# Transformer block with two-branch attention, gates and squared-ReLU feed-forward

A Trainium2 kernel in raw Bass, and a series of changes to it. Each change is traced through the code, then its result is given.

The kernel streams the weights as numbered slabs: 18 for queries, keys and values, 16 for gates, 8 for branches, 8 for the output, then the feed-forward slabs in eight chunks. Each slab except the down slabs from `G_DOWN` on is loaded into `w_raw`, copied by Scalar (the second half of slab 0 by Pool) to `w_hi` and completed by Pool or Vector as the remainder `w_lo`, so that PE can add several float32r products per tile. The projections rotate over five PSUM banks through `acc(g)`. An attention loop of 32 steps of two units each interleaves scores, softmax, transposes and value products with the gate slabs. The engines run separate instruction streams, ordered only by semaphore counts such as `slab_done`, `pre_ready`, `acc_read` and `w_lo_ready`.

## The inputs

The reference program's inputs, by name, type and shape:

~~~text
x: float32 [1, 512, 1024]
rel_bias: float32 [32, 16]
g_mix: float32 [1, 1024]
w_in: float32 [1, 1024, 4352]
b_gate: float32 [1, 2048]
q_norm_a: float32 [1, 64]
k_norm_a: float32 [1, 64]
q_norm_b: float32 [1, 64]
k_norm_b: float32 [1, 64]
sinks: float32 [1, 8]
w_branch_a: float32 [1, 512, 1024]
w_branch_b: float32 [1, 512, 1024]
w_out: float32 [1, 1024, 1024]
g_ffn: float32 [1, 1024]
w_ff1: float32 [1, 1024, 4096]
w_ff2: float32 [1, 4096, 1024]
~~~

## The kernel

This version passes the check below. Parts that the changes do not touch are left out, as marked.

~~~python
import numpy as np
import concourse.bass as bass
from concourse import mybir
from contextlib import ExitStack
D, S, HD, DFF = 1024, 512, 64, 4096
P = 128
KT = D // P
QT = S // P
NBUCKET, MAXDIST, WINDOW = 32, 2048, 128
EPS = 1e-6
MASK = -1e30
NH = 16
N_QKV, N_GATE, N_BRANCH, N_OUT = 18, 16, 8, 8
G_GATE = N_QKV
G_BRANCH = G_GATE + N_GATE
G_OUT = G_BRANCH + N_BRANCH
G_FF = G_OUT + N_OUT
CHUNKS, TILES = 8, 4
N_FF = CHUNKS * TILES
G_DOWN = G_FF + N_FF
N_SLABS = G_DOWN + N_FF
LATE = G_BRANCH + 2
AHEAD = 7
RAW, WS = 4, 2
FIRST = 4
WARM_UP = 10
N_VA = 4
QKV_KIND = ["va"] * N_VA + ["k", "q", "q", "q", "q"] + ["k", "q"] * 4 + ["v"]
QKV_TILE = [None] * N_VA + [0, 1, 2, 3, 4] + [5, 9, 6, 10, 7, 11, 8, 12] + [0]
FIRST_A = 9
Y_B, Y_A = 1, 9
C_MIX, C_FFN, C_BGATE, C_NORM, C_SINK, N_PAR = 0, 8, 16, 32, 36, 44
T_A, T_B, N_TAB = 0, 640, 1024
B11, B12, B21, B22 = range(4)
PRODUCTS = 7
X_BANK, Z_BANK, Y_BANK = 0, 2, 4
BANK_OF = [X_BANK, Z_BANK, Y_BANK, X_BANK, Z_BANK, Y_BANK, Z_BANK]
READ_LAST = [3, 6, 5, 0, 1, 2, 4]
OPENS = (0, 1, 2)
SUM_OF = [None, 1, 3, 0, 3, 1, 2]
SLOT = [0, 1, 2, 3, 0, 1, 2]
FREED_BY = [4, 5, 6, 3, 0, 1, 2]
LAST_FREED_BY = [4, None, None, 3, 5, 6, 0]
U_ORDER = [0, 4, 1, 2, 3, 5, 6]
LAST_UNITS = [0, 3, 1, 2, 4, 5, 6]
LAST_HALF = 7
T_UNITS, B_UNITS = (1, 2, 4, 6), (0, 3, 5)
LAST_T_UNITS, LAST_B_UNITS = (1, 6), (0, 2, 3, 4, 5)
STEPS = 4 * NH // 2
def norm_column(slab):
    return C_NORM + (0 if slab < FIRST_A else 2) + (QKV_KIND[slab] == "q")
def build(nc, x_t, slabs, params, table, onehot, tab_dram, out):
    F32, R = mybir.dt.float32, mybir.dt.float32r
    ALU, ACT = mybir.AluOpType, mybir.ActivationFunctionType
    ctx = ExitStack()
    with ctx:
        def sb(name, shape, dt):
            return ctx.enter_context(nc.sbuf_tensor(name, shape, dt))
        def two(name, shape):
            at = nc.sbuf_base
            first = sb(name, shape, R)
            return first, nc.alloc_sbuf_tensor_at(name + "_again", shape, F32, offset=at)
        def sem(name):
            return ctx.enter_context(nc.semaphore(name))
        w_raw = sb("w_raw", [P, RAW, D], F32)
        w_hi, w_lo = sb("w_hi", [P, WS, D], R), sb("w_lo", [P, WS, D], R)
        x_hi, x_hi_again = two("x_hi", [P, KT, S])
        x_lo, x_lo_again = two("x_lo", [P, KT, S])
        qk_hi, qk_hi_again = two("qk_hi", [P, 13, S])
        qk_lo, qk_lo_again = two("qk_lo", [P, 13, S])
        v_parts = sb("v_parts", [P, 5, D], R)
        vb_parts = v_parts[:, 0, :].rearrange("p (r a d) -> p r a d", r=QT, a=4)
# ... lines 73 to 91 left out
        bank = [ctx.enter_context(nc.psum_tensor(f"bank{i}", [P, 512], F32)) for i in range(8)]
# ... lines 93 to 111 left out
        def flat(block):
            return block.rearrange("p a n -> p (a n)")
# ... lines 114 to 124 left out
        def w_slot(k, c):
            return last_hi[k] if isinstance(c, int) and c == CHUNKS - 1 and k in (1, 2) else None
        def unit_at(k, c):
            if isinstance(c, int) and c == CHUNKS - 1:
                return last_from[k], last_hi[k], last_lo[k]
            return unit_from[k], unit_hi[SLOT[k]], unit_lo[SLOT[k]]
        u_raw = probs
        def u_block(row, part):
            return u_raw[:, row:row + 3:2, S // 2 * part:S // 2 * (part + 1)]
        def halves(tile):
            return tile.rearrange("p (a n) -> p a n", a=2)
# ... lines 136 to 147 left out
        tab_stored = sem("tab_stored")
        bias_arrived = [sem(f"bias_arrived{i}") for i in range(4)]
        out_stored = sem("out_stored")
        const_ready, ident_ready = sem("const_ready"), sem("ident_ready")
        par_ready = sem("par_ready")
        w_hi_ready, w_lo_ready = sem("w_hi_ready"), sem("w_lo_ready")
        slab_done = sem("slab_done")
        acc_read = sem("acc_read")
        x_hi_ready, x_lo_ready = sem("x_hi_ready"), sem("x_lo_ready")
        xsq_ready, xsum_ready = sem("xsq_ready"), sem("xsum_ready")
        va_hi_ready, va_lo_ready = sem("va_hi_ready"), sem("va_lo_ready")
        r_col_ready = sem("r_col_ready")
        xsum_hi_ready, xsum_lo_ready = sem("xsum_hi_ready"), sem("xsum_lo_ready")
# ... lines 161 to 187 left out
        b_arrived = [sem(f"b_arrived{i}") for i in range(4)]
        t_ready, t_lo_ready, b_lo_ready = sem("t_ready"), sem("t_lo_ready"), sem("b_lo_ready")
        unit_hi_ready = sem("unit_hi_ready")
        product_done, sum_read = sem("product_done"), sem("sum_read")
        rest_sum_ready, half_done = sem("rest_sum_ready"), sem("half_done")
        out_ready = sem("out_ready")
        def qk_count(slab):
            return sum(kind in "qk" for kind in QKV_KIND[:slab])
        def v_count(slab):
            return sum(kind == "v" for kind in QKV_KIND[:slab])
        def read(g):
            return g - N_QKV + 1
        def acc(g):
            return bank[(0, 1, 2, 6, 7)[g % 5]]
        def is_v(g):
            return QKV_KIND[g] == "v"
        N_QK, N_V = qk_count(N_QKV), v_count(N_QKV)
        LAST_Q, LAST_V = N_QKV - 2, N_QKV - 1
        def ss_bank(n):
            return bank[3 + n % 2] if n < N_QK - 1 else acc(LAST_Q - 2)
        def va_tile(r):
            return acc(r)[:, :].rearrange("p (h d) -> p h d", h=2 * N_VA)
        def key_tiles(i, qt):
            nk = min(2, qt + 1) if i < 8 else qt + 1
            return qt + 1 - nk, nk
        HEADS = [slice(0, HD), slice(HD, P)]
        def units(step):
            p, qt = step // QT, QT - 1 - step % QT
            return [(2 * step + e, 2 * p + e, e, qt) for e in range(2)]
        def slot(u):
            return u % 4
        def query_columns(qt, count=1):
            return slice(P * (QT - qt - count), P * (QT - qt))
        def bias_columns(i, n):
            return slice((2 * P if i < 8 else S) - n, 2 * P if i < 8 else S)
        def key_columns(i, qt):
            k0, nk = key_tiles(i, qt)
            return slice(P * k0, P * (k0 + nk))
        SCORE_GROUPS = [(0, 1), (2, 3), (4, 5, 6), (7, 8, 9), (10, 11, 12), (13, 14, 15)]
# ... lines 227 to 229 left out
        def score_group(step):
            return next(group for group in SCORE_GROUPS if step in group)
        def score_width(step):
            _, i, _, qt = units(step)[0]
            return P * key_tiles(i, qt)[1]
# ... lines 235 to 246 left out
        def score_pairs(group):
            own = [at for at in group if at != third(group)]
            extra = [at for at in group if at == third(group)]
            return list(zip(extra + own, (extra + own)[::-1] if extra else own))
        def q_tile(i):
            return (1 + i // 2) if i < 8 else (Y_A + i // 2 - 4)
        def k_tile(i):
            return 0 if i < 8 else 5 + i // 2 - 4
        def y_tile(p):
            return (Y_B + p) if p < 4 else (Y_A + p - 4)
        def gate_bank(j):
            return bank[0] if j else bank[6]
        def branch_banks(n):
            return (bank[3], bank[1]) if n % 2 else (bank[0], bank[4])
        def y_bank(e):
            return bank[2] if e else bank[7]
        def y_part(i):
            return store[0:HD, 14 + i % 2, :] if i < NH - 4 else bias_m[0:HD, i % 2, :]
        def unit_count(k, c):
            order = LAST_UNITS if isinstance(c, int) and c == CHUNKS - 1 else range(PRODUCTS)
            return c * PRODUCTS + (list(order).index(k) + 1)
        def u_count(k, c):
            return c * PRODUCTS + (U_ORDER.index(k) + 1)
        def product_count(k, m, c):
            return c * (2 * PRODUCTS) + (2 * PRODUCTS + 2 * k + m + 1)
        def freed_count(k, c):
            by = (LAST_FREED_BY if isinstance(c, int) and c == CHUNKS - 1 else FREED_BY)[k]
            return product_count(by, 1, c) - (2 * PRODUCTS if by >= k else 0)
        def sum_at(k, m):
            return common[m] if k == 0 else sums[SUM_OF[k]][m]
        def tokens(j, m):
            return m + 2 * (j // 2)
        HALVES = [slice(0, S // 2), slice(S // 2, S)]
        def factor(j, m):
            t = tokens(j, m)
            return r2[:, t:t + 1]
        def load_first(engine, g):
            engine.dma_start(w_raw[:, g, 0:FIRST * P], slabs[g][:, 0:FIRST * P]).then_inc(first_arrived[g], 16)
        def load_rest(engine, g):
            engine.dma_start(w_raw[:, g, FIRST * P:D], slabs[g][:, FIRST * P:D]).then_inc(arrived[g], 16)
        block = ctx.enter_context(nc.Block())
        @block.sync
        def _(sp):
            def load_slab(g):
                if g >= RAW:
                    if g < RAW + 2:
                        sp.wait_ge(first_ready, g - RAW + 1)
                        sp.wait_ge(rest_ready, g - RAW + 1)
                    else:
                        sp.wait_ge(w_lo_ready, g - RAW)
                sp.dma_start(w_raw[:, g % RAW, :], slabs[g]).then_inc(arrived[g % RAW], 16)
            def load_bias(i):
                if i >= 4:
                    sp.wait_ge(max_ready, 8 * (i // 2 - 1))
                else:
                    sp.wait_ge(tab_stored, 16)
                at, n = (T_B, 2 * P) if i < 8 else (T_A, S)
                src = bass.AP(tensor=tab_dram.tensor, offset=i * N_TAB + at, ap=[[1, P], [1, n]])
                sp.dma_start(bias_m[:, i % 4, 0:n], src).then_inc(bias_arrived[i % 4], 16)
            sp.dma_start(par[:, :], params).then_inc(par_arrived, 16)
            for k in range(KT):
                if k == 4:
                    load_first(sp, 1)
                    load_rest(sp, 1)
                sp.dma_start(store[:, k, :], x_t[k]).then_inc(x_arrived[k], 16)
            sp.dma_start(hot, onehot).then_inc(tab_arrived, 16)
            sp.dma_start(tabw[0:NBUCKET, :], table).then_inc(tab_arrived, 16)
            def load_down(b, src):
                sp.dma_start(raw_b[b], src).then_inc(b_arrived[b], 16)
            def slab_of(c, g):
                if isinstance(c, int):
                    return slabs[c * TILES + g]
                at = sp.snap(c * TILES + g)
                return slabs[bass.ds(at, 1)].rearrange("a p n -> (a p) n")
            for g in range(2, G_FF + AHEAD):
# ... lines 322 to 330 left out
                if G_BRANCH + 6 <= g < G_OUT + 6:
                    n = g - G_BRANCH - 6
                    sp.wait_ge(acc_read, read(G_BRANCH + n))
                    sp.dma_start(store[:, n, :], x_t[n]).then_inc(x2_arrived[n], 16)
                if G_OUT + 5 <= g < G_OUT + 9:
                    if g == G_OUT + 5:
                        sp.wait_ge(max_ready, 2 * STEPS)
                        sp.wait_ge(slab_done, G_OUT)
                    b = (B11, B12, B22, B21)[g - G_OUT - 5]
                    load_down(b, slabs[G_DOWN + b])
                load_slab(g)
            def load_up(j, c):
                src = slab_of(c, G_FF + j)
                sp.wait_ge(w_lo_ready, c * TILES + (G_FF + j - RAW))
                sp.dma_start(w_raw[:, (G_FF + j) % RAW, :], src).then_inc(arrived[(G_FF + j) % RAW], 16)
            def reload(b, done, count, c):
                src = slab_of(c, G_DOWN + TILES + b)
                sp.wait_ge(done, count)
                load_down(b, src)
            def loads(c, ups):
# ... lines 351 to 359 left out
            def store_part(count, j, m, part):
                sp.wait_ge(out_ready, count)
                at = slice(S * (j % 2) + part.start, S * (j % 2) + part.stop)
                sp.dma_start(out[tokens(j, m)][:, at], sums[j][m][:, part]).then_inc(out_stored, 16)
# ... lines 364 to 369 left out
        def _(pool):
# ... lines 371 to 378 left out
            def split_lo(g, count):
                pool.wait_ge(w_hi_ready, count)
                pool.tensor_tensor(w_lo[:, g % WS, :], w_raw[:, g % RAW, :],
                                   w_hi[:, g % WS, :].bitcast(F32), ALU.subtract).then_inc(w_lo_ready, 1)
            def qk_split_lo(g):
                t, n = QKV_TILE[g], qk_count(g)
                pool.wait_ge(qk_hi_ready, n + 1)
                pool.tensor_tensor(qk_lo[:, t, :], pre[n % 2], qk_hi[:, t, :].bitcast(F32),
                                   ALU.subtract).then_inc(qk_lo_ready, 1)
            def normalise(step):
                for u, i, e, qt in units(step):
                    n = P * key_tiles(i, qt)[1]
                    pool.wait_ge(rec_ready, step + 1)
                    pool.tensor_scalar(probs[:, u % 4, 0:n], probs[:, u % 4, 0:n], rec[:, u % 8:u % 8 + 1], 1.0,
                                       ALU.mult, ALU.mult).then_inc(probs_ready, 1)
            def y_lo(p):
                pool.wait_ge(y_hi_ready, p + 1)
                pool.tensor_tensor(qk_lo[:, y_tile(p), :], y_both[:, :], qk_hi[:, y_tile(p), :].bitcast(F32),
                                   ALU.subtract).then_inc(y_lo_ready, 1)
            pool.wait_ge(w_lo_ready, 3)
            for s in range(4, G_GATE + 2):
                if s == 5:
                    pool.wait_ge(r_col_ready, 1)
                split_lo(s, s + 3)
                if s - 4 >= N_VA:
                    qk_split_lo(s - 4)
            for step in range(STEPS + 1):
                if step >= 1:
                    normalise(step - 1)
# ... lines 408 to 410 left out
                    s = G_GATE + 2 + (step - 3) // 2
                    split_lo(s, s + 3)
                if step >= 8 and step % 4 == 0:
                    y_lo(step // 4 - 2)
            split_lo(G_BRANCH + 1, G_BRANCH + 4)
            split_lo(LATE + 1, LATE + 4)
            for g in range(LATE + 2, G_FF + 3):
                split_lo(g, g + 3)
            def up_lo(j, c):
                split_lo(G_FF + j, c * TILES + (G_FF + j + 3))
            def down_lo(k, c):
                from_, high, low = unit_at(k, c)
                pool.wait_ge(unit_hi_ready, unit_count(k, c))
                pool.tensor_tensor(low, from_, high.bitcast(F32), ALU.subtract).then_inc(b_lo_ready, 1)
            def chunk_lows(c):
                down_lo(0, c)
# ... lines 427 to 432 left out
            def last_lows(c):
                down_lo(0, c)
                up_lo(3, c)
                pool.wait_ge(s_ready, c * 4 + 4)
                down_lo(2, c)
                pool.wait_ge(u_lo_ready, u_count(2, c))
                down_lo(3, c)
                down_lo(4, c)
                pool.wait_ge(u_lo_ready, u_count(3, c))
                down_lo(5, c)
            with pool.Fori(0, CHUNKS - 1) as c:
                chunk_lows(c)
            last_lows(CHUNKS - 1)
        @block.scalar
        def _(act):
            def split_hi(g, c=0):
                act.wait_ge(arrived[g % RAW], 16 * (g // RAW + 1) + c * (16 * TILES // RAW))
                if g >= WS:
                    act.wait_ge(slab_done, c * TILES + (g - WS + 1))
                act.activation(w_hi[:, g % WS, :], w_raw[:, g % RAW, :], ACT.Copy).then_inc(w_hi_ready, 1)
            def hi_part(g, part, loaded):
                act.wait_ge(loaded, 16)
                act.activation(w_hi[:, g, part], w_raw[:, g, part], ACT.Copy).then_inc(w_hi_ready, 1)
            load_first(act, 0)
            act.preload_act_table_set("natural_log_exp_and_others")
# ... lines 458 to 481 left out
            def power(out_, square, in_, ready, count):
                act.activation(out_, in_, ACT.Ln).then_inc(ready, 1)
                act.wait_ge(ready, count - 2)
                act.activation(out_, out_, ACT.Exp, scale=-0.5).then_inc(ready, 1)
                act.wait_ge(ready, count - 1)
                act.activation(square, out_, ACT.Square).then_inc(ready, 1)
            def qkv_hi(g):
                n, t = qk_count(g), QKV_TILE[g]
                act.wait_ge(pre_ready, n + 1)
                if t in hot_tile:
                    act.wait_ge(tab_done, 2)
                act.activation(qk_hi[:, t, :], pre[n % 2], ACT.Copy).then_inc(qk_hi_ready, 1)
            def v_hi(g):
                act.wait_ge(vt_done, v_count(g) + 1)
                act.activation(vb_parts[:, :, 0::2, :],
                               bank[5][:, :].rearrange("p (t e d) -> p t e d", t=QT, e=2),
                               ACT.Copy).then_inc(v_hi_ready, 1)
            def qkv_root(g):
                n = qk_count(g)
                act.wait_ge(ss_read, n + 1)
                if n >= 2:
                    act.wait_ge(fix_ready, 2 * (n - 1))
                power(root[n % 2], root_sq[n % 2], mean_sq[n % 2], root_ready, 3 * n + 3)
            def va_hi(r):
                act.wait_ge(slab_done, N_VA)
                act.wait_ge(r_col_ready, r + 1)
                act.activation(va_hi_part[r], va_tile(r), ACT.Copy,
                               scale=r_col[:, r:r + 1]).then_inc(va_hi_ready, 1)
            split_hi(3)
            split_hi(4)
            act.wait_ge(ms_ready, 1)
            power(r_root, r_root_sq, r_inv_sq, r_root_ready, 3)
# ... lines 514 to 516 left out
            def table_hi():
                act.wait_ge(tab_arrived, 32)
                act.wait_ge(const_ready, 3)
                act.activation(tabw_hi, tabw, ACT.Copy).then_inc(tabw_hi_ready, 1)
                for h in range(2):
                    act.activation(hot_r[h], hot[:, S * h:S * h + S], ACT.Copy).then_inc(hot_ready, 1)
            for g in range(N_VA, N_QKV):
                split_hi(g + 2)
# ... lines 525 to 562 left out
            def y_hi(p):
                act.wait_ge(y_sum_ready, 2 * p + 2)
                act.activation(qk_hi[:, y_tile(p), :], y_both[:, :], ACT.Copy).then_inc(y_hi_ready, 1)
# ... lines 566 to 594 left out
            def x1_rows_copy(n):
                act.wait_ge(x1t_done, n + 1)
                act.activation(x1_rows[:, :, P * n:P * n + P], bank[n % 5][:, :].rearrange("p (t n) -> p t n", t=QT),
                               ACT.Copy).then_inc(x1_rows_ready, 1)
# ... lines 599 to 605 left out
            def relu(j, c):
                act.wait_ge(slab_done, c * TILES + (G_FF + j + 1))
                act.activation(u_raw[:, j % TILES, :], bank[7 - j % 2][:, :], ACT.Relu).then_inc(relu_ready, 1)
            def square(j, c):
                act.wait_ge(relu_ready, c * TILES + (j + 1))
                u = u_raw[:, j % TILES, :]
                act.activation(u, u, ACT.Square).then_inc(u_ready, 1)
            def down_hi(k, c):
                from_, high, _ = unit_at(k, c)
                if k in T_UNITS:
                    act.wait_ge(t_ready, c * 4 + {1: 2, 2: 1, 4: 3, 6: 4}[k])
                else:
                    act.wait_ge(b_arrived[{0: B11, 3: B21, 5: B22}[k]], c * 16 + 16)
                if high is w_slot(k, c):
                    act.wait_ge(slab_done, c * TILES + (G_FF + k + 2))
                else:
                    act.wait_ge(product_done, freed_count(k, c))
                act.activation(high, from_, ACT.Copy).then_inc(unit_hi_ready, 1)
            def u_part_hi(k, c):
                if k in (1, 2, 4, 5):
                    act.wait_ge(s_ready, c * 4 + {4: 1, 2: 2, 1: 3, 5: 4}[k])
                else:
                    act.wait_ge(u_ready, c * TILES + (3 if k == 0 else 4))
                act.activation(halves(x_hi[:, k, :]), u_from[k], ACT.Copy).then_inc(u_hi_ready, 1)
            def mean_squares(t):
                act.activation(flat(store[:, 2 * t:2 * t + 2, :]), x1_rows[:, t, :], ACT.Square,
                               accum_out=ms2[:, t:t + 1]).then_inc(ms2_ready, 1)
            def chunk(c, first=False):
                down_hi(0, c)
                down_hi(1, c)
                down_hi(2, c)
                relu(1, c)
                split_hi(G_FF + 3, c)
                square(1, c)
                if first:
                    act.wait_ge(x1_rows_ready, KT)
                    mean_squares(0)
                    mean_squares(1)
                down_hi(3, c)
                relu(2, c)
                split_hi(G_FF + 4, c)
                square(2, c)
                u_part_hi(0, c)
                u_part_hi(4, c)
                if first:
                    mean_squares(2)
                    mean_squares(3)
                relu(3, c)
                square(3, c)
                for k in U_ORDER[2:]:
                    u_part_hi(k, c)
                split_hi(G_FF + 5, c)
                split_hi(G_FF + 6, c)
                down_hi(4, c)
                act.wait_ge(u_lo_ready, c * PRODUCTS + PRODUCTS)
                relu(4, c)
                square(4, c)
                down_hi(5, c)
                down_hi(6, c)
            def last_chunk(c):
                down_hi(0, c)
                relu(1, c)
                split_hi(G_FF + 3, c)
                square(1, c)
                down_hi(3, c)
                relu(2, c)
                square(2, c)
                u_part_hi(0, c)
                down_hi(1, c)
                u_part_hi(4, c)
# ... lines 676 to 694 left out
        def _(dve):
# ... lines 696 to 732 left out
            def split_lo(g, lots):
                dve.wait_ge(w_hi_ready, g + 3)
                dve.tensor_tensor(w_lo[:, g % WS, :], w_raw[:, g % RAW, :],
                                  w_hi[:, g % WS, :].bitcast(F32), ALU.subtract).then_inc(w_lo_ready, lots)
# ... lines 737 to 749 left out
            def refine(out_, root_, square, x, ready, count):
# ... lines 751 to 753 left out
                dve.scalar_tensor_tensor(out=out_, in0=out_, scalar=1.5, in1=root_, op0=ALU.add,
                                         op1=ALU.mult).then_inc(ready, 1)
            def qk_split_squares(g):
                n = qk_count(g)
# ... lines 758 to 760 left out
                dve.tensor_tensor(sq_lo[n % 2], sq[n % 2], sq_hi[n % 2].bitcast(F32),
                                  ALU.subtract).then_inc(sq_lo_ready, 1)
            def x_mean_square():
                dve.wait_ge(ms_done, 1)
                dve.tensor_scalar(r_inv_sq, bank[5][:, :], EPS, None, ALU.add).then_inc(ms_ready, 1)
                dve.wait_ge(r_root_ready, 3)
                refine(r_all[:, :], r_root, r_root_sq, r_inv_sq, r_ready, 2)
                dve.wait_ge(ident_ready, 2)
                dve.wait_ge(r_ready, 2)
                dve.wait_ge(xsum_lo_ready, 1)
            def r_column(r):
                if r:
                    dve.wait_ge(r_col_ready, r)
                dve.tensor_tensor_reduce(out=diagonal, in0=r_all[:, P * r:P * r + P], in1=ident[:, :], scale=1.0,
                                         scalar=0.0, op0=ALU.mult, op1=ALU.add,
                                         accum_out=r_col[:, r:r + 1]).then_inc(r_col_ready, 1)
            def va_lo(r):
                dve.wait_ge(va_hi_ready, r + 1)
                dve.scalar_tensor_tensor(out=va_lo_part[r], in0=va_tile(r), scalar=r_col[:, r:r + 1],
                                         in1=va_hi_part[r].bitcast(F32), op0=ALU.mult,
                                         op1=ALU.subtract).then_inc(va_lo_ready, 1)
            def qk_mean(g):
                n = qk_count(g)
# ... lines 784 to 786 left out
                dve.scalar_tensor_tensor(out=mean_sq[n % 2], in0=r_inv_sq, scalar=EPS, in1=ss_bank(n)[:, :],
                                         op0=ALU.mult, op1=ALU.add).then_inc(ss_read, 1)
            def qk_norm(g):
                n = qk_count(g)
                dve.wait_ge(root_ready, 3 * n + 3)
                if n:
                    dve.wait_ge(pre_ready, n)
                refine(fix, root[n % 2], root_sq[n % 2], mean_sq[n % 2], fix_ready, 2 * n + 2)
                dve.wait_ge(fix_ready, 2 * n + 2)
                if n >= 2:
                    dve.wait_ge(qk_lo_ready, n - 1)
                dve.wait_ge(par_ready, 2)
                c = norm_column(g)
                to = pre[n % 2][:, ::-1] if QKV_KIND[g] == "q" else pre[n % 2]
                dve.scalar_tensor_tensor(out=to, in0=acc(g)[:, :], scalar=par[:, c:c + 1],
                                         in1=fix, op0=ALU.mult, op1=ALU.mult).then_inc(pre_ready, 1)
            def v_scale(g):
# ... lines 804 to 806 left out
                if n:
                    dve.wait_ge(vt_done, n)
                dve.tensor_tensor(pre_v, acc(g)[:, :], r_all[:, :], ALU.mult).then_inc(pre_v_ready, 1)
            def v_split_lo(g):
                t = QKV_TILE[g]
                dve.wait_ge(v_hi_ready, v_count(g) + 1)
                dve.tensor_tensor(vb_parts[:, :, 1::2, :],
                                  bank[5][:, :].rearrange("p (t e d) -> p t e d", t=QT, e=2),
                                  vb_parts[:, :, 0::2, :].bitcast(F32),
                                  ALU.subtract).then_inc(v_lo_ready, 1)
            def table_half(h):
                dve.wait_ge(tab_done, h + 1)
                dve.tensor_copy(tab[:, S * h:S * h + S], bank[5][0:NH, :]).then_inc(tab_copied, 1)
            x_mean_square()
            r_column(0)
            va_lo(0)
            for r in range(1, QT):
                r_column(r)
            for r in range(1, QT):
                va_lo(r)
            for g in range(N_VA, N_QKV):
                if g in (10, 11):
                    table_half(g - 10)
                if g == 8:
                    dve.wait_ge(tabw_hi_ready, 1)
                    dve.tensor_tensor(tabw_lo, tabw, tabw_hi.bitcast(F32), ALU.subtract).then_inc(tabw_lo_ready, 1)
                if not is_v(g):
                    qk_split_squares(g)
# ... lines 835 to 840 left out
            def scores_max(u, i, e, qt):
                n = P * key_tiles(i, qt)[1]
                step = u // 2
                dve.wait_ge(scores_done, 2 * (score_group(step)[-1] + 1))
                if qt == QT - 1:
                    dve.wait_ge(bias_arrived[i % 4], 16 * (i // 4 + 1))
                if u >= 4:
                    dve.wait_ge(pt_done, u - 3)
                dve.tensor_tensor_reduce(
                    out=probs[:, u % 4, 0:n], in0=scores_at(step, e), in1=bias_m[:, i % 4, bias_columns(i, n)],
                    scale=-1.0, scalar=par[:, C_SINK + i:C_SINK + i + 1] if i < 8 else 3e38,
                    op0=ALU.add, op1=ALU.min, accum_out=neg[:, u % 8:u % 8 + 1]).then_inc(max_ready, 1)
            def reciprocals(step):
                dve.wait_ge(exp_ready, 2 * step + 2)
                c = 2 * step % 8
                dve.reciprocal(rec[:, c:c + 2], den[:, c:c + 2]).then_inc(rec_ready, 1)
            def probs_t_lo(u, i, e, qt):
                keys = key_columns(i, qt)
                dve.wait_ge(pt_hi_ready, u + 1)
                dve.tensor_tensor(pt_lo[:, slot(u), keys], bank[5 + e][:, keys], pt_hi[:, slot(u), keys].bitcast(F32),
                                  ALU.subtract).then_inc(pt_lo_ready, 1)
            def gate_scale(j):
                dve.wait_ge(slab_done, G_GATE + j + 1)
                dve.tensor_tensor(store[:, j, :], gate_bank(j)[:, :], r_all[:, :],
                                  ALU.mult).then_inc(acc_read, 1)
            def y_sums(p):
                for i in (2 * p, 2 * p + 1):
                    dve.wait_ge(y_part_ready, i + 1)
                    if p:
                        dve.wait_ge(y_lo_ready, p)
                    dve.tensor_tensor(y_both[HEADS[i % 2], ::-1], y_bank(i % 2)[0:HD, :], y_part(i),
                                      ALU.add).then_inc(y_sum_ready, 1)
            def y_lo(p):
                dve.wait_ge(y_hi_ready, p + 1)
                dve.tensor_tensor(qk_lo[:, y_tile(p), :], y_both[:, :], qk_hi[:, y_tile(p), :].bitcast(F32),
                                  ALU.subtract).then_inc(y_lo_ready, 1)
            dve.wait_ge(par_ready, 3)
            for step in range(STEPS + 2):
                if step >= 2 and step % 2 == 0:
                    gate_scale((step - 2) // 2)
                if 0 < step <= STEPS:
                    reciprocals(step - 1)
                for e in range(2):
                    if step >= 2:
                        probs_t_lo(*units(step - 2)[e])
                    if step < STEPS:
                        scores_max(*units(step)[e])
                    if step == 1 and e == 1:
                        v_split_lo(LAST_V)
                if step == 2:
                    qk_norm(LAST_Q)
                if step >= 6 and step % 4 == 2:
                    y_sums(step // 4 - 1)
            y_sums(NH // 2 - 1)
            y_lo(NH // 2 - 1)
            for n in range(N_BRANCH):
                g = G_BRANCH + n
# ... lines 898 to 901 left out
                dve.tensor_tensor(tmp_a, branch_banks(n)[1][:, :], store[:, n, :],
                                  ALU.mult).then_inc(part_ready, 1)
                dve.tensor_tensor(tmp_b, branch_banks(n)[0][:, :], store[:, 8 + n, :],
                                  ALU.mult).then_inc(acc_read, 1)
                if g + 2 == LATE:
                    dve.wait_ge(w_hi_ready, LATE + 3)
                    dve.wait_ge(w_lo_ready, LATE - 1)
                    dve.tensor_tensor(w_lo[:, LATE % WS, :], w_raw[:, LATE % RAW, :],
                                      w_hi[:, LATE % WS, :].bitcast(F32), ALU.subtract).then_inc(w_lo_ready, 1)
# ... lines 911 to 935 left out
            def weight_sum_3(c):
                dve.tensor_tensor(raw_b[B12], raw_b[B22], raw_b[B12], ALU.subtract).then_inc(t_ready, 1)
            def weight_sum_4(c):
                dve.wait_ge(b_arrived[B21], c * 16 + 16)
                dve.tensor_tensor(t_2, raw_b[B21], t_2, ALU.subtract).then_inc(t_ready, 1)
# ... lines 941 to 947 left out
            def down_lo(k, c):
                from_, high, low = unit_at(k, c)
                dve.wait_ge(unit_hi_ready, unit_count(k, c))
                dve.tensor_tensor(low, from_, high.bitcast(F32), ALU.subtract).then_inc(t_lo_ready, 1)
# ... lines 952 to 967 left out
            def u_sums(c):
                u_sums_odd(c)
                for k in U_ORDER[2:]:
                    u_part_lo(k, c)
# ... lines 972 to 1040 left out
            def last_products(k, m, ready):
                dve.wait_ge(product_done, product_count(k, m, c))
                scaled(SUM_OF[k], m, bank[BANK_OF[k] + m][:, :], ready)
# ... lines 1044 to 1072 left out
        def _(pe):
# ... lines 1074 to 1081 left out
            def weight(g, kt):
                c = slice(P * kt, P * kt + P)
                return w_hi[:, g % WS, c], w_lo[:, g % WS, c]
            def slab_part(g, acc, moving, kts, start=True, stop=True):
                return products(acc[:, :], [weight(g, kt) + moving(kt) for kt in kts], start, stop)
            def from_x(kt):
                return x_hi[:, kt, :], x_lo[:, kt, :]
            def from_qk(kt):
                return qk_hi[:, kt, :], qk_lo[:, kt, :]
# ... lines 1091 to 1111 left out
            def qkv_read(g):
                if g < N_VA:
                    pe.wait_ge(va_lo_ready, g + 1)
                elif is_v(g):
                    pe.wait_ge(pre_v_ready, v_count(g) + 1)
                else:
                    pe.wait_ge(pre_ready, qk_count(g) + 1)
# ... lines 1119 to 1127 left out
            def mean_square(out_):
                mean = mean_ones.to_broadcast([P, P])
                pe.wait_ge(xsum_hi_ready, 1)
                pe.matmul(out_[:, :], mean, x_sum_hi, start=True, stop=False)
                pe.wait_ge(xsum_lo_ready, 1)
                pe.matmul(out_[:, :], mean, x_sum_lo, start=False, stop=True).then_inc(ms_done, 1)
# ... lines 1134 to 1138 left out
            def keys_part(part, kt, r):
                return part[:, kt, P * r:P * r + P]
            def va_weight(kt):
                g, at = kt // 2, slice(S * (kt % 2), S * (kt % 2) + S)
                return w_hi[:, g % WS, at], w_lo[:, g % WS, at]
# ... lines 1144 to 1157 left out
            for kt in range(KT):
                if kt < 4:
                    pe.wait_ge(w_hi_ready, kt + 1)
                else:
                    pe.wait_ge(w_lo_ready, kt // 2)
                if kt < 2:
                    order = [(r, n) for n in range(3) for r in range(QT)]
                else:
                    order = [(r, n) for r in range(QT) for n in range(3)]
                for r, n in order:
                    last = va_product(kt, r, n)
                if kt % 2:
                    last.then_inc(slab_done, 1)
                if kt == 6:
                    mean_square(bank[5])
            AFTER = {(g, KT - 1): g - 1 for g in range(N_VA + 2, LAST_V)}
            AFTER[N_VA + 2, 2] = N_VA
            AFTER[LAST_V, 6] = LAST_Q
            for g in range(N_VA, N_QKV):
                pe.wait_ge(w_lo_ready, g)
                if g >= 5:
                    qkv_read(g - 5)
                for kt in range(KT):
# ... lines 1181 to 1183 left out
                    if (g, kt) in ((10, 2), (11, 2)):
                        table_product(g - 10)
                last.then_inc(slab_done, 1)
            def scores(step):
                group = score_group(step)
# ... lines 1189 to 1192 left out
                for pair in score_pairs(group):
                    if pair[1] == third(group):
                        pe.wait_ge(scores_done, 2 * group[0] + 2)
                    for a in range(3):
                        for u, i, e, qt in (units(of)[e] for e, of in enumerate(pair)):
# ... lines 1198 to 1201 left out
                            if a == 2:
                                last.then_inc(scores_done, 1)
            def probs_transpose(step):
                for u, i, e, qt in units(step):
                    pe.wait_ge(probs_ready, u + 1)
                    if u >= 2:
                        pe.wait_ge(pt_lo_ready, u - 1)
                    elif u == 1:
                        pe.wait_ge(acc_read, read(G_GATE))
                    k0, nk = key_tiles(i, qt)
                    for j in range(nk):
                        r = P * (k0 + j)
                        last = pe.transpose(bank[5 + e][:, r:r + P], probs[:, u % 4, P * j:P * j + P], ident[:, :])
                    last.then_inc(pt_done, 1)
            def values(step):
                for (u, i, e, high), (_, _, _, low) in zip(units(step - 1), units(step)):
# ... lines 1218 to 1235 left out
                    if low == 0:
                        last.then_inc(pv_done, 1)
            def gate_part(j, kts, stop):
                g = G_GATE + j
                if kts[0] == 0:
                    pe.wait_ge(w_lo_ready, g)
                    if j:
                        pe.wait_ge(acc_read, read(g - 1))
                    else:
                        qkv_read(g - 5)
                last = slab_part(g, gate_bank(j), from_x, kts, kts[0] == 0, stop)
                if stop:
                    last.then_inc(slab_done, 1)
            pe.wait_ge(qk_lo_ready, qk_count(FIRST_A))
            pe.wait_ge(ss_read, N_QK - 1)
            for step in range(STEPS):
                if step == 2:
                    pe.wait_ge(ss_read, N_QK)
                    pe.wait_ge(pre_v_ready, N_V)
                    pe.wait_ge(v_lo_ready, N_V)
                    pe.wait_ge(va_lo_ready, QT)
                if step == 4:
                    pe.wait_ge(pre_ready, N_QK)
# ... lines 1259 to 1313 left out
            def x1_transpose(n):
                pe.wait_ge(acc_read, read(G_OUT + n))
                if n >= 5:
                    pe.wait_ge(x1_rows_ready, n - 4)
                for t in range(QT):
                    last = pe.transpose(bank[n % 5][:, P * t:P * t + P], store[:, n, P * t:P * t + P], ident[:, :])
                    if (n, t) == (N_OUT - 2, 0):
                        last.then_inc(product_done, 2 * PRODUCTS)
                last.then_inc(x1t_done, 1)
            out_part(0, range(KT - 1))
            out_part(1, [0, 1])
            out_part(0, [KT - 1])
            out_part(1, range(2, KT))
            x1_transpose(0)
            for n in range(2, N_OUT):
                out_part(n, range(KT))
                x1_transpose(n - 1)
            def up(j, c):
                g = G_FF + j
                pe.wait_ge(w_lo_ready, c * TILES + g)
                if j >= 2:
                    pe.wait_ge(relu_ready, c * TILES + (j - 1))
                slab_part(g, bank[7 - j % 2], from_qk, range(KT)).then_inc(slab_done, 1)
            def product_part(k, m, out_, high, low, cols, opens):
                to = out_[:, cols]
                for p in range(2):
# ... lines 1340 to 1346 left out
            def product(k, c, final=False):
# ... lines 1348 to 1356 left out
                for m in range(2):
# ... lines 1358 to 1366 left out
                    else:
                        product_part(k, m, out_, high, low, slice(0, S), k in OPENS).then_inc(product_done, 1)
            pe.wait_ge(w_lo_ready, G_FF)
            for kt in range(KT):
                pe.wait_ge(x1_lo_ready, kt + 1)
                last = slab_part(G_FF, bank[7], from_qk, [kt], kt == 0, kt == KT - 1)
            last.then_inc(slab_done, 1)
            x1_transpose(N_OUT - 1)
            with pe.Fori(0, CHUNKS - 2) as c:
                for j in range(1, TILES + 1):
                    up(j, c)
                for k in range(PRODUCTS):
                    product(k, c)
            b, c = CHUNKS - 2, CHUNKS - 1
            for j in range(1, TILES + 1):
                up(j, b)
            for k in range(5):
                product(k, b)
            for j in range(1, TILES):
                up(j, c)
# ... lines 1387 to 1404 left out
def as_slabs(w):
    n = w.shape[1] // P
    return w.reshape(KT, P, n, P).transpose(2, 1, 0, 3).reshape(n, P, D)
def kernel(**inputs):
# ... lines 1409 to 1427 left out
    def columns(v):
        return v.reshape(-1, P).T
    def twice(v):
        return np.tile(v.reshape(-1, 1), (2, 1))
    params = np.concatenate(
        [columns(a["g_mix"]), columns(a["g_ffn"]), columns(a["b_gate"]), twice(a["k_norm_b"]),
         twice(a["q_norm_b"]), twice(a["k_norm_a"]), twice(a["q_norm_a"]),
         np.tile(a["sinks"].reshape(1, 8)[:, order_b], (P, 1))], axis=1)
# ... lines 1436 to 1443 left out
    aps = [nc.dram_tensor(k, v.shape, F32, kind="ExternalInput").ap() for k, v in arrays.items()]
    tab_dram = nc.dram_tensor("tab_dram", (NH, N_TAB), F32, kind="Internal").ap()
    out = nc.dram_tensor("out", (QT, P, D), F32, kind="ExternalOutput").ap()
# ... lines 1447 to 1450 left out
~~~

## The check

Each version is built for the chip and then run in the instruction-level simulator with its race detector on. The run must end, and the outputs must be finite and agree with the reference within bounds. A version can fail by a data race (a PSUM bank conflict among them), a semaphore race, a deadlock, NaN or inf, wrong values, a read of memory that it has not written, or a refusal by the build. The simulator fills memory that was never written with NaN and refuses most reads of bytes that still belong to an earlier tile.

## Change 1, to the kernel above

This one passes the check and is taken as given; later changes start from it.

~~~diff
--- before.py
+++ after.py
@@ -254,8 +254,6 @@
             return 0 if i < 8 else 5 + i // 2 - 4
         def y_tile(p):
             return (Y_B + p) if p < 4 else (Y_A + p - 4)
-        def gate_bank(j):
-            return bank[0] if j else bank[6]
         def branch_banks(n):
             return (bank[3], bank[1]) if n % 2 else (bank[0], bank[4])
         def y_bank(e):
@@ -397,8 +395,6 @@
                                    ALU.subtract).then_inc(y_lo_ready, 1)
             pool.wait_ge(w_lo_ready, 3)
             for s in range(4, G_GATE + 2):
-                if s == 5:
-                    pool.wait_ge(r_col_ready, 1)
                 split_lo(s, s + 3)
                 if s - 4 >= N_VA:
                     qk_split_lo(s - 4)
@@ -504,7 +500,7 @@
                 power(root[n % 2], root_sq[n % 2], mean_sq[n % 2], root_ready, 3 * n + 3)
             def va_hi(r):
                 act.wait_ge(slab_done, N_VA)
-                act.wait_ge(r_col_ready, r + 1)
+                act.wait_ge(r_col_ready, QT)
                 act.activation(va_hi_part[r], va_tile(r), ACT.Copy,
                                scale=r_col[:, r:r + 1]).then_inc(va_hi_ready, 1)
             split_hi(3)
@@ -768,12 +764,12 @@
                 dve.wait_ge(ident_ready, 2)
                 dve.wait_ge(r_ready, 2)
                 dve.wait_ge(xsum_lo_ready, 1)
-            def r_column(r):
-                if r:
-                    dve.wait_ge(r_col_ready, r)
-                dve.tensor_tensor_reduce(out=diagonal, in0=r_all[:, P * r:P * r + P], in1=ident[:, :], scale=1.0,
-                                         scalar=0.0, op0=ALU.mult, op1=ALU.add,
-                                         accum_out=r_col[:, r:r + 1]).then_inc(r_col_ready, 1)
+                for r in range(QT):
+                    if r:
+                        dve.wait_ge(r_col_ready, r)
+                    dve.tensor_tensor_reduce(out=diagonal, in0=r_all[:, P * r:P * r + P], in1=ident[:, :], scale=1.0,
+                                             scalar=0.0, op0=ALU.mult, op1=ALU.add,
+                                             accum_out=r_col[:, r:r + 1]).then_inc(r_col_ready, 1)
             def va_lo(r):
                 dve.wait_ge(va_hi_ready, r + 1)
                 dve.scalar_tensor_tensor(out=va_lo_part[r], in0=va_tile(r), scalar=r_col[:, r:r + 1],
@@ -818,11 +814,7 @@
                 dve.wait_ge(tab_done, h + 1)
                 dve.tensor_copy(tab[:, S * h:S * h + S], bank[5][0:NH, :]).then_inc(tab_copied, 1)
             x_mean_square()
-            r_column(0)
-            va_lo(0)
-            for r in range(1, QT):
-                r_column(r)
-            for r in range(1, QT):
+            for r in range(QT):
                 va_lo(r)
             for g in range(N_VA, N_QKV):
                 if g in (10, 11):
@@ -861,7 +853,7 @@
                                   ALU.subtract).then_inc(pt_lo_ready, 1)
             def gate_scale(j):
                 dve.wait_ge(slab_done, G_GATE + j + 1)
-                dve.tensor_tensor(store[:, j, :], gate_bank(j)[:, :], r_all[:, :],
+                dve.tensor_tensor(store[:, j, :], bank[0][:, :], r_all[:, :],
                                   ALU.mult).then_inc(acc_read, 1)
             def y_sums(p):
                 for i in (2 * p, 2 * p + 1):
@@ -880,6 +872,8 @@
                     gate_scale((step - 2) // 2)
                 if 0 < step <= STEPS:
                     reciprocals(step - 1)
+                if step == 2:
+                    qk_norm(LAST_Q)
                 for e in range(2):
                     if step >= 2:
                         probs_t_lo(*units(step - 2)[e])
@@ -887,8 +881,6 @@
                         scores_max(*units(step)[e])
                     if step == 1 and e == 1:
                         v_split_lo(LAST_V)
-                if step == 2:
-                    qk_norm(LAST_Q)
                 if step >= 6 and step % 4 == 2:
                     y_sums(step // 4 - 1)
             y_sums(NH // 2 - 1)
@@ -1170,8 +1162,7 @@
                     last.then_inc(slab_done, 1)
                 if kt == 6:
                     mean_square(bank[5])
-            AFTER = {(g, KT - 1): g - 1 for g in range(N_VA + 2, LAST_V)}
-            AFTER[N_VA + 2, 2] = N_VA
+            AFTER = {(g, KT - 1): g - 1 for g in range(N_VA + 1, LAST_V)}
             AFTER[LAST_V, 6] = LAST_Q
             for g in range(N_VA, N_QKV):
                 pe.wait_ge(w_lo_ready, g)
@@ -1242,8 +1233,8 @@
                     if j:
                         pe.wait_ge(acc_read, read(g - 1))
                     else:
-                        qkv_read(g - 5)
-                last = slab_part(g, gate_bank(j), from_x, kts, kts[0] == 0, stop)
+                        qkv_read(g - 3)
+                last = slab_part(g, bank[0], from_x, kts, kts[0] == 0, stop)
                 if stop:
                     last.then_inc(slab_done, 1)
             pe.wait_ge(qk_lo_ready, qk_count(FIRST_A))
~~~

## Change 2, on top of change 1

~~~diff
--- before.py
+++ after.py
@@ -22,6 +22,7 @@
 LATE = G_BRANCH + 2
 AHEAD = 7
 RAW, WS = 4, 2
+CHUNK_SLOTS = TILES // WS
 FIRST = 4
 WARM_UP = 10
 N_VA = 4
@@ -63,7 +64,8 @@
         def sem(name):
             return ctx.enter_context(nc.semaphore(name))
         w_raw = sb("w_raw", [P, RAW, D], F32)
-        w_hi, w_lo = sb("w_hi", [P, WS, D], R), sb("w_lo", [P, WS, D], R)
+        w_hi = sb("w_hi", [P, WS, D], R)
+        w_lo, w_lo_again = two("w_lo", [P, WS, D])
         x_hi, x_hi_again = two("x_hi", [P, KT, S])
         x_lo, x_lo_again = two("x_lo", [P, KT, S])
         qk_hi, qk_hi_again = two("qk_hi", [P, 13, S])
@@ -151,6 +153,8 @@
         const_ready, ident_ready = sem("const_ready"), sem("ident_ready")
         par_ready = sem("par_ready")
         w_hi_ready, w_lo_ready = sem("w_hi_ready"), sem("w_lo_ready")
+        w_minus_ready = sem("w_minus_ready")
+        w_lo_added = [sem(f"w_lo_added{i}") for i in range(WS)]
         slab_done = sem("slab_done")
         acc_read = sem("acc_read")
         x_hi_ready, x_lo_ready = sem("x_hi_ready"), sem("x_lo_ready")
@@ -191,6 +195,8 @@
         product_done, sum_read = sem("product_done"), sem("sum_read")
         rest_sum_ready, half_done = sem("rest_sum_ready"), sem("half_done")
         out_ready = sem("out_ready")
+        def lo_added(j, c):
+            return 16 * (CHUNK_SLOTS * c + (j - 1) // WS + 1)
         def qk_count(slab):
             return sum(kind in "qk" for kind in QKV_KIND[:slab])
         def v_count(slab):
@@ -290,6 +296,8 @@
                     if g < RAW + 2:
                         sp.wait_ge(first_ready, g - RAW + 1)
                         sp.wait_ge(rest_ready, g - RAW + 1)
+                    elif g - RAW > G_FF:
+                        sp.wait_ge(w_lo_added[(g - RAW) % WS], lo_added(g - RAW - G_FF, 0))
                     else:
                         sp.wait_ge(w_lo_ready, g - RAW)
                 sp.dma_start(w_raw[:, g % RAW, :], slabs[g]).then_inc(arrived[g % RAW], 16)
@@ -339,7 +347,7 @@
                 load_slab(g)
             def load_up(j, c):
                 src = slab_of(c, G_FF + j)
-                sp.wait_ge(w_lo_ready, c * TILES + (G_FF + j - RAW))
+                sp.wait_ge(w_lo_added[(G_FF + j - RAW) % WS], lo_added(j - RAW, c))
                 sp.dma_start(w_raw[:, (G_FF + j) % RAW, :], src).then_inc(arrived[(G_FF + j) % RAW], 16)
             def reload(b, done, count, c):
                 src = slab_of(c, G_DOWN + TILES + b)
@@ -410,10 +418,17 @@
                     y_lo(step // 4 - 2)
             split_lo(G_BRANCH + 1, G_BRANCH + 4)
             split_lo(LATE + 1, LATE + 4)
-            for g in range(LATE + 2, G_FF + 3):
+            for g in range(LATE + 2, G_FF + 1):
                 split_lo(g, g + 3)
+            for g in (G_FF + 1, G_FF + 2):
+                pool.wait_ge(w_hi_ready, g + 3)
+                pool.tensor_tensor(w_lo[:, g % WS, :], w_raw[:, g % RAW, :],
+                                   w_hi[:, g % WS, :].bitcast(F32), ALU.subtract).then_inc(w_lo_added[g % WS], 16)
             def up_lo(j, c):
-                split_lo(G_FF + j, c * TILES + (G_FF + j + 3))
+                g = G_FF + j
+                pool.wait_ge(w_minus_ready, c * TILES + (j - 2))
+                pool.dma_start(w_lo_again[:, g % WS, :], w_raw[:, g % RAW, :],
+                               accum_op=ALU.add).then_inc(w_lo_added[g % WS], 16)
             def down_lo(k, c):
                 from_, high, low = unit_at(k, c)
                 pool.wait_ge(unit_hi_ready, unit_count(k, c))
@@ -623,6 +638,10 @@
                 else:
                     act.wait_ge(u_ready, c * TILES + (3 if k == 0 else 4))
                 act.activation(halves(x_hi[:, k, :]), u_from[k], ACT.Copy).then_inc(u_hi_ready, 1)
+            def split_minus(j, c):
+                g = G_FF + j
+                act.activation(w_lo[:, g % WS, :], w_raw[:, g % RAW, :], ACT.Copy,
+                               scale=-1.0).then_inc(w_minus_ready, 1)
             def mean_squares(t):
                 act.activation(flat(store[:, 2 * t:2 * t + 2, :]), x1_rows[:, t, :], ACT.Square,
                                accum_out=ms2[:, t:t + 1]).then_inc(ms2_ready, 1)
@@ -632,6 +651,7 @@
                 down_hi(2, c)
                 relu(1, c)
                 split_hi(G_FF + 3, c)
+                split_minus(3, c)
                 square(1, c)
                 if first:
                     act.wait_ge(x1_rows_ready, KT)
@@ -640,6 +660,7 @@
                 down_hi(3, c)
                 relu(2, c)
                 split_hi(G_FF + 4, c)
+                split_minus(4, c)
                 square(2, c)
                 u_part_hi(0, c)
                 u_part_hi(4, c)
@@ -651,7 +672,9 @@
                 for k in U_ORDER[2:]:
                     u_part_hi(k, c)
                 split_hi(G_FF + 5, c)
+                split_minus(5, c)
                 split_hi(G_FF + 6, c)
+                split_minus(6, c)
                 down_hi(4, c)
                 act.wait_ge(u_lo_ready, c * PRODUCTS + PRODUCTS)
                 relu(4, c)
@@ -662,6 +685,7 @@
                 down_hi(0, c)
                 relu(1, c)
                 split_hi(G_FF + 3, c)
+                split_minus(3, c)
                 square(1, c)
                 down_hi(3, c)
                 relu(2, c)
@@ -1197,8 +1221,6 @@
                     pe.wait_ge(probs_ready, u + 1)
                     if u >= 2:
                         pe.wait_ge(pt_lo_ready, u - 1)
-                    elif u == 1:
-                        pe.wait_ge(acc_read, read(G_GATE))
                     k0, nk = key_tiles(i, qt)
                     for j in range(nk):
                         r = P * (k0 + j)
@@ -1321,7 +1343,7 @@
                 x1_transpose(n - 1)
             def up(j, c):
                 g = G_FF + j
-                pe.wait_ge(w_lo_ready, c * TILES + g)
+                pe.wait_ge(w_lo_added[g % WS], lo_added(j, c))
                 if j >= 2:
                     pe.wait_ge(relu_ready, c * TILES + (j - 1))
                 slab_part(g, bank[7 - j % 2], from_qk, range(KT)).then_inc(slab_done, 1)
~~~

For the up slabs from 53 on the change builds `w_lo` by a negated copy and an accumulating DMA, counted on `w_lo_added`, and drops a wait in `probs_transpose`. Two things are to be checked: whether each `lo_added` count releases `up` and `load_up` only after that slab's split is complete, and whether `split_minus` overwrites a `w_lo` slot only after its last read.

`lo_added(1, 0)` and `lo_added(2, 0)` are 16, and Pool's `tensor_tensor` splits of slabs 51 and 52 each add 16 to their slot's semaphore. `lo_added(3, 0)` is 32, reached when that slot's first DMA has landed; `lo_added(1, 1)` is 48, the count after `up_lo(5, 0)`. The counts fit the slabs. `split_minus(3, c)` stands on Scalar behind `split_hi(G_FF + 3, c)`, which for chunk 0 waits for `slab_done` 52. Slab 51, the last user of slot 1, is then finished, so the second place holds.

`two` makes `w_lo` and `w_lo_again` separate tensors at one offset. `split_minus` writes the slot as `w_lo`. `up_lo` then issues `pool.dma_start(w_lo_again[:, g % WS, :], w_raw[:, g % RAW, :],` with `accum_op=ALU.add`. The Trainium skill's DMA page says that an accumulate reads its destination. Those bytes still belong to `w_lo`, so the simulator refuses the read.

On a chip both names are the same addresses, and this read would do no harm.

Verdict: it reads memory that it has not written, or goes out of bounds.

Result: the version read memory that it had not written, or went out of bounds.

~~~text
RuntimeError: Attempt to read data for sbuf tensor w_lo_again_49 (id: 9) accessed memory that's potentially conflicting with
  - w_lo (line 59, 
~~~

## Change 3, on top of change 1

~~~diff
--- before.py
+++ after.py
@@ -395,6 +395,8 @@
                                    ALU.subtract).then_inc(y_lo_ready, 1)
             pool.wait_ge(w_lo_ready, 3)
             for s in range(4, G_GATE + 2):
+                if s == 5:
+                    pool.wait_ge(r_col_ready, 1)
                 split_lo(s, s + 3)
                 if s - 4 >= N_VA:
                     qk_split_lo(s - 4)
@@ -1197,8 +1199,6 @@
                     pe.wait_ge(probs_ready, u + 1)
                     if u >= 2:
                         pe.wait_ge(pt_lo_ready, u - 1)
-                    elif u == 1:
-                        pe.wait_ge(acc_read, read(G_GATE))
                     k0, nk = key_tiles(i, qt)
                     for j in range(nk):
                         r = P * (k0 + j)
~~~

The change restores Pool's wait on `r_col_ready` before `split_lo(5)` and removes the wait on `acc_read` before the second unit's transpose in `probs_transpose`. Two things are to be checked: whether all earlier reads of `bank[6]` are complete before that transpose writes it, and whether `r_col_ready` can reach 1 without work that Pool does after its wait.

`acc` puts token tile 3 of slabs 0 to 3, then slabs 8 and 13, in `bank[6]`; in the version it starts from, every gate slab uses `bank[0]`. `qkv_read(g - 5)` before slabs 8 and 13 covers the reads of that token tile and of slab 8. Slab 13 is read last by `qk_norm(13)`, behind `root_ready` 30, the root of its own mean square; this raises `pre_ready` to 10. `qk_norm(14)` waits for that 10. Vector's attention loop calls `qk_norm` only for `LAST_Q`, so both stand before the loop. In step 1 Vector issues `reciprocals(0)`; Pool's `normalise(0)` waits for `rec_ready` 1, and unit 1's transpose for `probs_ready` 2. The chain puts the read before the write.

`r_col_ready` 1 comes from the first reduction in `x_mean_square`, after `ms_done` 1 and `r_root_ready` 3. PE gives `ms_done` at `kt == 6`, behind `w_lo_ready` 3, which Pool has itself seen before its loop. Scalar's root follows `split_hi(4)`, which needs `slab_done` 3. Neither count includes `split_lo(5)`, and the kernel above holds Pool at the same line.

Verdict: it passes the check.

Result: the version passed the check.

## Change 4, on top of change 1

~~~diff
--- before.py
+++ after.py
@@ -254,6 +254,8 @@
             return 0 if i < 8 else 5 + i // 2 - 4
         def y_tile(p):
             return (Y_B + p) if p < 4 else (Y_A + p - 4)
+        def gate_bank(j):
+            return bank[0] if j else bank[6]
         def branch_banks(n):
             return (bank[3], bank[1]) if n % 2 else (bank[0], bank[4])
         def y_bank(e):
@@ -853,7 +855,7 @@
                                   ALU.subtract).then_inc(pt_lo_ready, 1)
             def gate_scale(j):
                 dve.wait_ge(slab_done, G_GATE + j + 1)
-                dve.tensor_tensor(store[:, j, :], bank[0][:, :], r_all[:, :],
+                dve.tensor_tensor(store[:, j, :], gate_bank(j)[:, :], r_all[:, :],
                                   ALU.mult).then_inc(acc_read, 1)
             def y_sums(p):
                 for i in (2 * p, 2 * p + 1):
@@ -872,8 +874,6 @@
                     gate_scale((step - 2) // 2)
                 if 0 < step <= STEPS:
                     reciprocals(step - 1)
-                if step == 2:
-                    qk_norm(LAST_Q)
                 for e in range(2):
                     if step >= 2:
                         probs_t_lo(*units(step - 2)[e])
@@ -881,6 +881,8 @@
                         scores_max(*units(step)[e])
                     if step == 1 and e == 1:
                         v_split_lo(LAST_V)
+                if step == 2:
+                    qk_norm(LAST_Q)
                 if step >= 6 and step % 4 == 2:
                     y_sums(step // 4 - 1)
             y_sums(NH // 2 - 1)
@@ -1233,8 +1235,8 @@
                     if j:
                         pe.wait_ge(acc_read, read(g - 1))
                     else:
-                        qkv_read(g - 3)
-                last = slab_part(g, bank[0], from_x, kts, kts[0] == 0, stop)
+                        qkv_read(g - 5)
+                last = slab_part(g, gate_bank(j), from_x, kts, kts[0] == 0, stop)
                 if stop:
                     last.then_inc(slab_done, 1)
             pe.wait_ge(qk_lo_ready, qk_count(FIRST_A))
~~~

The change puts gate slab 0 back in `bank[6]` through `gate_bank`, for both `gate_part` and `gate_scale`, and returns `qk_norm(LAST_Q)` to after the unit loop. Two things are to be checked: whether `qkv_read(g - 5)` covers the last read of `bank[6]` before `gate_part` writes it, and whether `probs_transpose` writes `bank[6]` only after `gate_scale(0)` has read it.

For slab 18, `qkv_read(g - 5)` is `qkv_read(13)`. Slab 13 is a key slab with `qk_count(13)` = 9, so PE waits for `pre_ready` 10. The tenth increment is the last line of `qk_norm(13)`, which reads `acc(13)`, and 13 % 5 = 3 selects `bank[6]`. That line stands behind `root_ready` 30, the root of the same slab's mean square. Token tile 3 of slabs 0 to 3 and slab 8, also in `bank[6]`, were covered by `qkv_read` before slabs 8 and 13. The bank is free when `gate_part` starts.

`gate_part` and `gate_scale` now both use `gate_bank(j)`: `bank[6]` for 0, `bank[0]` for the rest. Slab 15, in `bank[0]` before gate slab 1, is read by `qk_norm(15)`, which Vector issues before `gate_scale(0)`; gate slab 1 waits for the `acc_read` 1 of `gate_scale(0)`, as in the kernel above. Unit 1's transpose writes `bank[5 + e]`, which is `bank[6]`, after `pe.wait_ge(acc_read, read(G_GATE))`, a wait for 1. The first increment of `acc_read` is that of `gate_scale(0)`, after `slab_done` 19. It heads Vector's step 2, ahead of `probs_t_lo(*units(step - 2)[e])`, so it needs no `probs_transpose` first. `qk_norm(LAST_Q)` stands again where the kernel above has it, and PE asks for its `pre_ready` 13 at step 4.

Verdict: it passes the check.

Result: the version passed the check.
